# A change to a kernel

A Trainium2 kernel in raw Bass. Each change is traced through the code before it is run; then its result is given, and at the end why.

## The inputs

From the reference program:

~~~python
D_MODEL = 1024
BATCH = 1
SEQ = 256
DEPTH = 2
N_BRANCH = 4
MIX_W = D_MODEL // N_BRANCH
HEAD_DIM = 64
CONV_A_K = 31
NA_HEADS = MIX_W // HEAD_DIM
NA_ROWS = 8
NA_COLS = 16
GRID_W = 64
DIL_HEADS = MIX_W // HEAD_DIM
DIL_PAIRS = ((128, 1), (512, 4), (2048, 16))
SWA_Q_HEADS = MIX_W // HEAD_DIM
SWA_KV_HEADS = SWA_Q_HEADS // 2
SWA_WINDOW = 128
Q_BLOCK = 128
ROPE_THETA = 500000.0
ROPE_DIMS = HEAD_DIM // 4
D_FF = 2816
FFN_CONV_K = 3
EPS = 1e-6
NEG_INF = -1e30
IN_SIZES = (
    N_BRANCH * D_MODEL,
    2 * MIX_W,
    3 * NA_HEADS * HEAD_DIM,
    3 * DIL_HEADS * HEAD_DIM,
    SWA_Q_HEADS * HEAD_DIM,
    2 * SWA_KV_HEADS * HEAD_DIM,
)
N_IN = sum(IN_SIZES)
IN_SPLITS = [int(s) for s in np.cumsum(IN_SIZES)[:-1]]
DEPTH_2 = 1
CHUNK = 128
SSD_INNER = D_MODEL
SSD_HEADDIM = 64
SSD_HEADS = SSD_INNER // SSD_HEADDIM
SSD_GROUPS = 2
SSD_STATE = 128
SSD_CONV = 4
SSD_CONV_DIM = SSD_INNER + 2 * SSD_GROUPS * SSD_STATE
LRU_WIDTH = D_MODEL
LRU_BLOCKS = 4
def setup_inputs(seed=0):
    out = dict(first_inputs(seed))
    for name, value in second_inputs(seed + 1).items():
        if name != "x":
            out[name + "_2"] = value
    return out
def setup_inputs(seed=0):
    import zlib
    import numpy as np
    out = dict(_drawn_inputs(seed))
    spreads = {}
    factors = {'g_mix': 3.23,
     'gate_b': 8.0,
     'a_conv_b': 4.246,
     'a_ln_g': 3.628,
     'a_ln_b': 8.0,
     'na_qn': 8.0,
     'na_kn': 8.0,
     'na_rpb': 3.077,
     'dil_qn': 8.0,
     'dil_kn': 8.0,
     'swa_qn': 8.0,
     'swa_kn': 8.0,
     'swa_sink': 8.0,
     'ffn_conv_b': 4.457,
     'norm_mix_2': 3.556,
     'ssd_conv_b_2': 5.661,
     'ssd_norm_2': 29.068,
     'lru_conv_b_2': 8.386,
     'lru_b_a_2': 35.22,
     'lru_b_i_2': 50.322,
     'norm_ffn_2': 14.743,
     'ffn_conv_b_2': 21.062,
     'norm_final_2': 23.243,
     'ssd_d_2': 64.0}
    for name, (base, spread) in spreads.items():
        noise = np.random.default_rng([zlib.crc32(name.encode()), seed]).standard_normal(out[name].shape)
        drawn = base * np.exp(spread * noise) if base else spread * noise
        out[name] = __import__('jax').numpy.asarray(drawn.astype(out[name].dtype))
    for name, factor in factors.items():
        out[name] = (out[name] * factor).astype(out[name].dtype)
    return out
~~~

## The kernel

This version passes the check below. Parts that the changes do not touch are left out, as marked.

~~~python
from contextlib import ExitStack, contextmanager
import numpy as np
import concourse.bass as bass
from concourse import mybir
F32 = mybir.dt.float32
F32R = mybir.dt.float32r
ALU = mybir.AluOpType
ACT = mybir.ActivationFunctionType
AX = mybir.AxisListType.X
P = 128
T = 256
D = 1024
CH = D // P
# ... lines 14 to 16 left out
RING = 4
# ... lines 18 to 20 left out
QKT = 11
VT = 5
TAPS = 31
FF1 = 2816 // P
GROUP_UNITS = ((4, 5, 4), (5, 1, 4), (10, 1, 4), (15, 2, 2))
GROUP_TILES = (3, 4, 4)
GROUP_KEYS = ((2, 1), (1, 2), (0, 2))
GROUP_ROPE = ((1, 2), (3, 1), (0, 4))
GROUP_AT = (0, 3, 7)
# ... lines 30 to 35 stand in the diff
PAD1 = -UNITS1 % RING
REAL = DEPTH * UNITS1
SWA_TILE = 8
SPARE1, SPARE2 = (2, 3), (3, 0)
BRANCH_AT = (0, 1, 2, 4, 6, 8, 10, 12)
OUT_AT = (3, 5, 7, 9, 11, 13, 14, 15)
BRANCH_ORDER = [*BRANCH_AT[:LAG + 1]] + [k for c in range(CH - LAG - 1) for k in (OUT_AT[c], BRANCH_AT[c + LAG + 1])] + [*OUT_AT[CH - LAG - 1:]]
PIECES = [
# ... lines 44 to 52 left out
P1, NP1 = columns([("g_mix", CH), ("g_ffn", CH), ("gate_b", 4 * CH), ("conv_w", 2 * TAPS), ("conv_b", 2),
                   ("ln_g", 2), ("ln_b", 2), ("qk_g", QKT), ("sink", 4), ("ffn", 8 * FF1)])
# ... lines 55 to 68 left out
K1, NK1 = columns([("hstat", QKT * 2 * QKT), ("hsel", QKT * P), ("perm", P), ("cos", T), ("sin", T),
# ... lines 70 to 74 left out
        self.n, self.loops, self.n_loops, self.last = {}, [], 0, None
# ... lines 76 to 82 left out
    def skip(self, sem, k=1, role="wait"):
        self.n[(sem.name, role)] = self.n.get((sem.name, role), 0) + k * STEP.get(sem.name, 1)
    def next(self, sem, k=1, role="wait"):
        self.skip(sem, k, role)
        return self.value(sem, role)
    def inc(self, sem, k=1):
        self.skip(sem, k, "made")
        self.last = sem
        return k * STEP.get(sem.name, 1)
# ... lines 92 to 97 left out
        before = dict(self.n)
# ... lines 99 to 106 left out
def program(nc, t, per_trip, found, blocks=3):
    with ExitStack() as ctx:
# ... lines 109 to 115 left out
        w_hi = [sb(f"w_hi{s}", D, F32R) for s in range(RING)]
        w_lo = [sb(f"w_lo{s}", D, F32R) for s in range(RING)]
        both = sb("both", 2 * CH * T, F32R)
        h_hi, h_lo = (both, 0), (both, 1)
        y_hi, y_lo = sb("y_hi", 2 * CH * T, F32R), sb("y_lo", 2 * CH * T, F32R)
# ... lines 121 to 124 left out
        A1, NA1 = columns([("gates", 4 * CH * T), ("qk", QKT * T), ("v", 2 * VT * P), ("u", 2 * (T + TAPS - 1)),
# ... lines 126 to 137 left out
        psum = ctx.enter_context(nc.psum_tensor("psum", [P, 8 * 512], F32))
        def a1(name, lo, n):
            return arena[:, A1[name] + lo:A1[name] + lo + n]
# ... lines 141 to 156 left out
        def group_squares(g):
            heads = 2 * GROUP_TILES[g]
            return a1("gates", 16 * T, 1024).rearrange("p (r h d) -> p r h d", r=2, d=HD)[:, :, 0:heads]
        def group_tokens(g, half, lo, n):
            return a1("gates", 20 * T + g % 2 * 1024 + half * 512 + lo, n)
        def head_factors(buf, g):
            return buf[:, 0:4 * QKT].rearrange("p (r h) -> p r h", r=2)[:, :, 2 * GROUP_AT[g]:2 * (GROUP_AT[g] + GROUP_TILES[g])]
# ... lines 164 to 167 left out
        def bank(b, lo=0, n=512):
            return psum[:, b * 512 + lo:b * 512 + lo + n]
        def tok(buf, half, lo=0, n=D):
            return buf[:, half * D + lo:half * D + lo + n]
        def slot(s):
            return bank(4 + s, 0, T)
# ... lines 174 to 177 left out
        heads_sel = y_hi[0:HEADS, CH * T:CH * T + HEADS * P]
        acs_hi, acs_lo = f_hi[0:HEADS, 0:T], f_lo[0:HEADS, 0:T]
        def low_part(k):
            return bank(4 + k, T, T), a1("sc", k * T, T)
# ... lines 182 to 188 left out
        def chunk(buf, c, n=1):
            if isinstance(buf, tuple):
                return part_of(buf, c, 0, T)
            return buf[:, c * T:(c + n) * T] if isinstance(c, int) else buf[:, bass.ds(c * T, n * T)]
        raw_full = [signal(f"raw_full{s}", 16) for s in range(RING)]
        hi_ready, lo_ready = signal("hi_ready"), signal("lo_ready")
        unit_done = signal("unit_done")
        slot_free = signal("slot_free")
        act_free = signal("act_free")
# ... lines 198 to 202 left out
        vec, act_own = signal("vec"), signal("act_own")
# ... lines 204 to 244 left out
        def _(sp):
            d = Desk(sp, "sp", per_trip, found)
            sp.dma_start(common[:, :], t["common"]).then_inc(loaded, d.inc(loaded))
            for q in range(4):
                sp.dma_start(chunk(pre if q < 2 else arena, 2 * (q % 2), 2).rearrange("p (c t) -> p c t", c=2),
# ... lines 250 to 252 left out
            def load_group(at, u, s):
# ... lines 254 to 260 left out
                unit = t["units"][at + first:at + first + step * (n - 1) + 1:step, :, lo:lo + D // n].rearrange("u p c -> p u c")
                sp.dma_start(raw[s][:, :].rearrange("p (u c) -> p u c", u=n), unit).then_inc(raw_full[s], d.inc(raw_full[s]))
            def load(index, s):
                sp.wait_ge(hi_ready, d.next(hi_ready))
                sp.wait_ge(lo_ready, d.next(lo_ready))
                unit = t["units"][index] if isinstance(index, int) else t["units"][bass.ds(index, 1)].rearrange("a p c -> p (a c)")
                sp.dma_start(raw[s][:, :], unit).then_inc(raw_full[s], d.inc(raw_full[s]))
            for s in range(RING):
                load_group(0, RING + s, s)
            sp.dma_start(ck("cos", 0, NK1 - K1["cos"]), t["consts1"][:, K1["cos"]:]).then_inc(consts1_full, d.inc(consts1_full))
            for layer in range(DEPTH):
# ... lines 272 to 278 stand in the diff
                        load_group(at, u, s)
                    else:
                        load(at + order[u], s)
                first, end = layer * UNITS1 + len(order), (layer + 1) * UNITS1
                ahead = -first % RING
# ... lines 284 to 303 left out
        def _(pool):
            d = Desk(pool, "pool", per_trip, found)
            def low(s):
                pool.wait_ge(raw_full[s], d.next(raw_full[s]))
                pool.wait_ge(hi_ready, d.next(hi_ready))
                pool.wait_ge(unit_done, d.next(unit_done, 1, "slot"))
                pool.tensor_tensor(w_lo[s][:, 0:D // 2], raw[s][:, 0:D // 2], w_hi[s][:, 0:D // 2].bitcast(F32), ALU.subtract)
                pool.tensor_tensor(w_lo[s][:, D // 2:D], raw[s][:, D // 2:D], w_hi[s][:, D // 2:D].bitcast(F32), ALU.subtract)\
# ... lines 312 to 318 left out
        def _(act):
            d = Desk(act, "act", per_trip, found)
            units_hi = [0]
            def high(n=1):
                for _ in range(n):
                    if not d.loops and d.n.get((hi_ready.name, "made"), 0) >= total_units:
                        return
                    s = units_hi[0] % RING
                    units_hi[0] += 1
                    act.wait_ge(raw_full[s], d.next(raw_full[s]))
                    act.wait_ge(unit_done, d.next(unit_done, 1, "slot"))
                    act.activation(w_hi[s][:, :], raw[s][:, :], ACT.Copy).then_inc(hi_ready, d.inc(hi_ready))
            def root_mean_square(load):
                act.activation(small[:, 57:58], small[:, 60:61], ACT.Sqrt)
                for half in range(2):
# ... lines 334 to 340 left out
                    act.activation(small[:, 6 + half:7 + half], small[:, 9 + 2 * half:10 + 2 * half], ACT.Sqrt, scale=1.0 / D,
# ... lines 342 to 345 left out
                    act.activation(rows[:, half * P:(half + 1) * P], ident, ACT.Copy, scale=small[:, 4 + half:5 + half])\
                        .then_inc(diag_ready, d.inc(diag_ready))
            def norm(load, gain, ahead=0, new_params=False, beside=0):
# ... lines 349 to 352 left out
                for c in range(CH):
# ... lines 354 to 357 left out
                    act.activation(chunk(h_hi, c), turned_chunk(c), ACT.Copy, scale=prm[:, gain + c:gain + c + 1])\
# ... lines 359 to 361 left out
            def copy_low(k):
                src, dst = low_part(k)
                act.activation(dst, src, ACT.Copy).then_inc(low_out, d.inc(low_out))
            def late_norm(gain, spare, first):
# ... lines 366 to 371 left out
                for c in range(CH):
# ... lines 373 to 376 left out
                    act.activation(chunk(h_hi, c), raw_chunk(c, spare), ACT.Copy, scale=prm[:, gain + c:gain + c + 1])\
# ... lines 378 to 386 left out
                act.activation(small[:, 6:7], small[:, 0:1], ACT.Sqrt, scale=1.0 / D, bias=small[:, 60:61])
                act.activation(small[:, 7:8], small[:, 2:3], ACT.Sqrt, scale=1.0 / D, bias=small[:, 3:4])\
# ... lines 389 to 394 left out
                act.activation(rstd[:, :], bank(2, 0, T), ACT.Copy).then_inc(rows_ready, d.inc(rows_ready))
# ... lines 396 to 407 left out
            def turned_scores(h):
                act.wait_ge(pt_ready, d.next(pt_ready))
                act.activation(a1("pts", h * 512, 512), bank(2), ACT.Copy).then_inc(pts_ready, d.inc(pts_ready))
            def y_high(p):
                act.wait_ge(o_ready, d.next(o_ready))
                act.activation(chunk(y_hi, PIECES[p][4]), bank(3, T, T), ACT.Copy).then_inc(yhi_ready, d.inc(yhi_ready))
# ... lines 414 to 416 left out
            for layer in range(DEPTH):
# ... lines 418 to 423 left out
                act.activation(prm[:, P1["gate_b"]:P1["gate_b"] + 4 * CH], prm[:, P1["gate_b"]:P1["gate_b"] + 4 * CH], ACT.Copy, scale=0.5)\
                    .then_inc(act_own, d.inc(act_own))
                act.wait_ge(d.last, d.made(d.last))
                act.dma_start(a1("bias", 0, 4 * 2 * T), t["bias1"][layer])\
# ... lines 428 to 430 left out
                for k in range(2):
                    high()
                    act.wait_ge(unit_done, d.next(unit_done))
                    act.activation(a1("sg", k * T, T), slot(2 + k), ACT.Sigmoid).then_inc(sg_ready, d.inc(sg_ready))
                act.activation(small[:, 57:58], small[:, 60:61], ACT.Sqrt)
                def spread_gains():
                    act.wait_ge(gain_out, d.next(gain_out))
                    if layer == 0:
                        act.wait_ge(consts1_full, 16)
                        act.wait_ge(gain_out, d.next(gain_out))
                        act.activation(ck("hstat", 0, 4 * ROPE), bank(2, 6 * HD, 4 * ROPE), ACT.Copy).then_inc(act_own, d.inc(act_own))
                    for k, (first, step, n) in enumerate(((0, 3, 2), (4, 1, 2), (1, 5, 2), (7, 1, 2), (9, 1, 2), (2, 1, 1))):
                        rows_of_two = ck("hsel", 0, QKT * P).rearrange("p (t h d) -> p t h d", h=2, d=HD)[:, first:first + step * (n - 1) + 1:step]
                        row = bank(2, k * HD, HD).unsqueeze(1).unsqueeze(1).broadcast_to([P, n, 2, HD])
                        last = act.activation(rows_of_two, row, ACT.Copy, scale=1.0 if k % 2 else SCALE)
                    last.then_inc(gain_ready, d.inc(gain_ready))
                def squares(g):
                    act.wait_ge(unit_done, d.next(unit_done, 4))
                    for half in range(2):
                        act.activation(a1("gates", 16 * T + half * 512, GROUP_TILES[g] * P), group_bank(g, half)[:, 0:GROUP_TILES[g] * P], ACT.Square)\
                            .then_inc(qsq_ready, d.inc(qsq_ready))
                def roots(g):
                    act.wait_ge(qsum_ready, d.next(qsum_ready))
                    act.activation(head_factors(rows, g), head_factors(rows, g), ACT.Sqrt, scale=1.0 / HD, bias=small[:, 60:61])\
                        .then_inc(qsd_ready, d.inc(qsd_ready))
                def queries(g):
                    act.wait_ge(kn_ready, d.next(kn_ready))
                    for half in range(2):
                        lo, n = GROUP_KEYS[g]
                        tiles = slice(0, 4, 3) if lo == 1 else slice(0, 2) if lo else slice(2, 4)
                        last = act.activation(group_tokens(g, half, 0, 512).rearrange("p (t d) -> p t d", d=P)[:, tiles],
                                              group_bank(g, half).rearrange("p (t d) -> p t d", d=P)[:, tiles], ACT.Copy)
                        if GROUP_TILES[g] < 4:
                            last = act.activation(a1("v", (half * VT + VT - 1) * P, P), group_bank(g, half)[:, 3 * P:4 * P], ACT.Copy)
                    last.then_inc(act_free, d.inc(act_free, 2))
                def turned_tiles(b, j, n):
                    act.wait_ge(qt_ready, d.next(qt_ready))
                    act.activation(a1("qk", j * T, n * T), bank(b, 0, n * T), ACT.Copy).then_inc(qk_ready, d.inc(qk_ready))
# ... lines 469 to 483 left out
                for half in range(2):
                    last = act.activation(a1("v", half * VT * P, 4 * P), group_bank(3, half), ACT.Copy)
                last.then_inc(act_free, d.inc(act_free, 2))
                high()
                exps(0, 0)
                turned_tiles(2, GROUP_AT[2], 2)
                gate_tiles = [0]
# ... lines 491 to 498 stand in the diff
                turned_tiles(2, GROUP_AT[2] + 2, 2)
                for p in range(len(PIECES)):
                    more = p + 1 < len(PIECES)
                    high()
                    if p == LN_AT + 1:
                        act.wait_ge(hf_ready, d.next(hf_ready))
                        act.activation(a1("sg", 0, 2 * T), a1("conv", 0, 2 * T), ACT.Square).then_inc(sq_ready, d.inc(sq_ready))
                    if p == LN_AT + 2:
                        act.wait_ge(var_ready, d.next(var_ready))
                        act.activation(rows[:, :], bank(3, 0, T), ACT.Copy).then_inc(var_out, d.inc(var_out))
                    if not more:
                        act.activation(rows[:, :], rows[:, :], ACT.Sqrt, bias=small[:, 60:61]).then_inc(sd_ready, d.inc(sd_ready))
                        act.activation(small[:, 61:62], small[:, 60:61], ACT.Silu)
                    gate()
                    high()
                    turned_scores(0)
                    gate()
                    high()
                    turned_scores(1)
                    gate()
                    high()
                    if more:
                        exps(p + 1, 0)
                    else:
                        for k in range(2):
                            act.wait_ge(hf_ready, d.next(hf_ready))
                            act.activation(a1("sg", k * T, T), a1("conv", k * T, T), ACT.Silu,
                                           bias=prm[:, P1["ln_b"] + k:P1["ln_b"] + k + 1]).then_inc(act_own, d.inc(act_own))
                        act.wait_ge(d.last, d.made(d.last))
                        act.activation(chunk(y_hi, 0, 2), a1("sg", 0, 2 * T), ACT.Copy).then_inc(yhi_ready, d.inc(yhi_ready))
                    y_high(p)
                    gate()
# ... lines 531 to 539 stand in the diff
                        act.wait_ge(mixf_ready, d.next(mixf_ready))
                        act.activation(f_hi[:, b * T + k * n:b * T + (k + 1) * n], home[:, k * n:(k + 1) * n], ACT.Copy)\
# ... lines 542 to 555 stand in the diff
                    copy_low(k)
                def middle(j, b, k):
                    act.wait_ge(sum_ready, d.next(sum_ready))
                    cols = P1["ffn"] + 4 * k
                    at = (lambda o: prm[:, bass.ds(j * 8 + (cols + o), 1)])
                    act.activation(pre[:, (2 * b + k) * T:(2 * b + k + 1) * T], slot(2 * b + k), ACT.Identity,
                                   scale=at(1), bias=at(3)).then_inc(pre_ready, d.inc(pre_ready))
# ... lines 563 to 610 left out
            def next_slot():
                slots[0] += 1
                return (slots[0] - 1) % RING
            def take():
                high()
                act.wait_ge(unit_done, d.next(unit_done))
                return next_slot()
            def middle_tap(dst, tap, bias):
                s = take()
                act.wait_ge(init, 1)
                act.activation(dst, slot(s), ACT.Identity, scale=tap, bias=bias)\
                    .then_inc(pre_ready, d.inc(pre_ready))
            def parts_high(buf, c, src, n=1):
                act.activation(chunk(y_hi, buf * CH + c, n), src, ACT.Copy).then_inc(yhi2_ready, d.inc(yhi2_ready))
# ... lines 625 to 628 left out
            act.activation(p2("b_a", 0, 2 * CH), p2("b_a", 0, 2 * CH), ACT.Copy, scale=0.5).then_inc(act_own, d.inc(act_own))
# ... lines 630 to 635 left out
            act.activation(a2("dt", 0, T, HEADS), slot(s)[0:HEADS, :], ACT.Identity, bias=p2("dt_bias", 0, 1, HEADS))\
# ... lines 637 to 641 left out
            act.activation(small[0:HEADS, 58:59], small[0:HEADS, 58:59], ACT.Copy, scale=-1.0).then_inc(act_own, d.inc(act_own))
# ... lines 643 to 645 left out
            for c in range(SSD_T):
# ... lines 647 to 655 left out
                if c == 10:
                    act.wait_ge(cum_ready, d.next(cum_ready))
                    act.wait_ge(act_own, d.made(act_own))
                    act.activation(a2("dt", T, T, HEADS), bank(2, 0, T)[0:HEADS, :], ACT.Copy, scale=small[0:HEADS, 58:59])\
                        .then_inc(acs_ready, d.inc(acs_ready))
            act.wait_ge(soft_out, d.next(soft_out))
            for k, factor in enumerate((-4.0, 4.0)):
                act.activation(small[:, 24 + CH * k:32 + CH * k], small[:, 16:24], ACT.Copy, scale=factor).then_inc(act_own, d.inc(act_own))
            xbc_silu(SSD_T - 1)
            def decays(b):
                act.wait_ge(conv_done, d.next(conv_done))
                act.wait_ge(act_own, d.made(act_own))
                for c in (2 * b, 2 * b + 1):
                    last = act.activation(a2("xb", c * T, T), a2("r", c * T, T), ACT.Exp, scale=small[:, 24 + c:25 + c], bias=small[:, 24 + c:25 + c])
                last.then_inc(a_ready, d.inc(a_ready))
                for c in (2 * b, 2 * b + 1):
                    last = act.activation(a2("r", c * T, T), a2("r", c * T, T), ACT.Tanh, scale=small[:, 32 + c:33 + c], bias=small[:, 32 + c:33 + c])
                last.then_inc(at_ready, d.inc(at_ready))
            for b in range(4):
                for k in range(4):
# ... lines 676 to 680 left out
                    act.activation(a2(name, c * T, T), slot(next_slot()), ACT.Tanh, scale=0.5, bias=p2(bias, c))\
                        .then_inc(act_free, d.inc(act_free))
# ... lines 683 to 687 left out
            act.activation(acs_hi, a2("dt", T, T, HEADS), ACT.Copy).then_inc(acs_hi_ready, d.inc(acs_hi_ready))
# ... lines 689 to 701 left out
            def gated_branch():
                with d.loop(CH // RING * 2) as _:
                    for k in range(2):
                        act.activation(chunk(pre, k), slot(take()), ACT.Sigmoid).then_inc(act_out, d.inc(act_out))
# ... lines 706 to 708 left out
            for c in range(CH + 2):
                if c < CH:
                    act.activation(a2("merged", c * T, T), slot(take()), ACT.Gelu_apprx_tanh).then_inc(act_free, d.inc(act_free))
# ... lines 712 to 714 left out
                if c in (4, 5):
                    half = slice((c - 4) * D, (c - 3) * D)
                    act.activation(heads_sel[:, half], c2("sel", 0, HEADS * P, HEADS)[:, half], ACT.Copy).then_inc(sel_ready, d.inc(sel_ready))
# ... lines 718 to 725 left out
            for c in range(CH):
                act.activation(chunk(pre, (c + 2) % RING), slot(take()), ACT.Silu).then_inc(act_free, d.inc(act_free))
# ... lines 728 to 738 left out
            def gate_high(c):
                act.activation(a2("xdt", c * T, T), slot(take()), ACT.Silu).then_inc(act_free, d.inc(act_free))
# ... lines 741 to 755 left out
            for c in range(CH):
# ... lines 757 to 761 left out
                act.activation(chunk(pre, c % 2), slot(s), ACT.Sigmoid).then_inc(act_out, d.inc(act_out))
# ... lines 763 to 767 left out
                for y in RET_PARTS[c]:
                    act.wait_ge(prod_ready, d.next(prod_ready))
                    act.activation(chunk(y_hi, y), ar("y", y * T, T), ACT.Copy).then_inc(yhi2_ready, d.inc(yhi2_ready))
# ... lines 771 to 774 left out
            for c in range(CH):
                act.activation(chunk(pre, c % 2), slot(take()), ACT.Sigmoid).then_inc(act_out, d.inc(act_out))
# ... lines 777 to 841 left out
        def _(pe):
            d = Desk(pe, "pe", per_trip, found)
            n_units, n_slots = [0], [0]
            def next_slot():
                s = n_slots[0] % RING
                n_slots[0] += 1
                return s
            def mm3(out, hi, lo, r_hi, r_lo, start, stop, **kw):
                pe.matmul(out, hi, r_hi, start=start, stop=False, **kw)
                pe.matmul(out, lo, r_hi, start=False, stop=False, **kw)
                return pe.matmul(out, hi, r_lo, start=False, stop=stop, **kw)
            def blocks_of(w, k):
                return w[:, k * P:(k + 1) * P]
            def unit():
                s = n_units[0] % RING
                n_units[0] += 1
                pe.wait_ge(lo_ready, d.next(lo_ready))
                return s
# ... lines 860 to 988 left out
            def feed_forward(n):
                pair = []
                for _ in range(2):
                    pair.append((unit(), next_slot()))
                    pe.wait_ge(slot_free, d.next(slot_free))
                for c in range(CH):
                    pe.wait_ge(hlo_ready, d.next(hlo_ready))
                    for s, k in pair:
                        pe.matmul(bank(4 + k), blocks_of(w_hi[s], c), both[:, 2 * c * T:2 * (c + 1) * T], start=(c == 0), stop=False, skip_group_check=True)
                        last = pe.matmul(slot(k), blocks_of(w_lo[s], c), chunk(h_hi, c), start=False, stop=(c == CH - 1), skip_group_check=True)
# ... lines 999 to 1032 left out
            for layer in range(DEPTH):
                turn_norm()
                linear_unit(h_hi, h_lo, hlo_ready)
                for _ in range(3):
                    linear_unit(h_hi, h_lo)
                def group_unit(g, part):
                    s = unit()
                    if part == 0:
                        free = slot_free if g < 2 else act_free
                        pe.wait_ge(free, d.next(free, 2))
                        next_slot(), next_slot()
                    for half in range(2):
                        for c in range(2):
                            at = 2 * part + c, half * P, P
                            n = GROUP_UNITS[g][2]
                            hi, lo = (w[s].rearrange("p (u c x) -> p c u x", u=n, c=2)[:, c] for w in (w_hi, w_lo))
                            last = mm3(group_bank(g, half).rearrange("p (u x) -> p u x", u=n), part_of(h_hi, *at), part_of(h_lo, *at), hi, lo,
# ... lines 1050 to 1056 left out
                def fill():
                    linear_unit(h_hi, h_lo, free=act_free)
# ... lines 1059 to 1078 left out
                pe.wait_ge(act_free, d.value(act_free, "wait", -1))
                turn_tiles(2, (0, 1), 2)
                fill()
                pe.wait_ge(qk_ready, d.next(qk_ready))
                turn_tiles(2, (2, 3), 2)
                for p in range(len(PIECES)):
                    more = p + 1 < len(PIECES)
                    fill()
# ... lines 1087 to 1089 left out
                    fill()
                    pe.wait_ge(pts_ready, d.next(pts_ready))
                    turn_scores(p, 1)
                    if more:
                        scores(p + 1)
                    fill()
# ... lines 1096 to 1100 left out
                    if p == LN_AT + 1:
                        pe.wait_ge(hf_ready, d.next(hf_ready))
                    if p == LN_AT + 2:
                        pe.wait_ge(var_out, d.next(var_out))
# ... lines 1105 to 1111 stand in the diff
                    if p == LN_AT:
                        for k in range(2):
                            last = pe.matmul(bank(3, 0, T), ones256, a1("conv", k * T, T), start=(k == 0), stop=(k == 1))
                        last.then_inc(mean_ready, d.inc(mean_ready))
                    if p == LN_AT + 1:
                        pe.wait_ge(sq_ready, d.next(sq_ready))
# ... lines 1118 to 1124 stand in the diff
                def branch_unit(free):
                    s = unit()
                    pe.wait_ge(free, d.next(free, 2))
                    pair = [next_slot(), next_slot()]
                    for n in range(NG1):
                        o = bank(4 + pair[n // 2], n % 2 * T, T)
                        for c in (2 * n, 2 * n + 1):
                            last = mm3(o, blocks_of(w_hi[s], c), blocks_of(w_lo[s], c), chunk(y_hi, c), chunk(y_lo, c),
                                       c == 2 * n, c == 2 * n + 1)
                    last.then_inc(unit_done, d.inc(unit_done))
                def out_unit(c):
                    s = unit()
# ... lines 1137 to 1144 stand in the diff
                for c in range(CH - LAG - 1, CH - 2):
                    out_unit(c)
                last_two_turning(y_hi, y_lo, 2 * CH - 2, flo_ready)
                feed_forward(FF1 - 2)
                last_two(f_hi, f_lo, 0, flo_ready)
            turn_norm()
            linear_unit(h_hi, h_lo, hlo_ready)
            for _ in range(3):
                linear_unit(h_hi, h_lo)
            def linear_units(n, src_hi=h_hi, src_lo=h_lo):
# ... lines 1155 to 1161 left out
            for _ in range(CH - RING + 1):
                linear_unit(h_hi, h_lo)
            for c in range(SSD_T):
                linear_unit(h_hi, h_lo, free=None if c == 3 else slot_free)
# ... lines 1166 to 1175 left out
            y1_hi, y1_lo = y_hi[:, CH * T:2 * CH * T], y_lo[:, CH * T:2 * CH * T]
# ... lines 1177 to 1179 left out
            for b in range(4):
                s = unit()
                for k in range(4):
                    o = slot(next_slot())
                    free = act_free if b and k < 3 else slot_free
                    pe.wait_ge(free, d.next(free))
                    for c in range(2):
                        last = mm3(o, blocks_of(w_hi[s], 2 * k + c), blocks_of(w_lo[s], 2 * k + c),
                                   chunk(y1_hi, 2 * b + c), chunk(y1_lo, 2 * b + c), c == 0, c == 1)
# ... lines 1189 to 1198 left out
                linear_unit(h_hi, h_lo, free=act_free)
            linear_unit(h_hi, h_lo, free=act_free)
            linear_unit(h_hi, h_lo, free=act_free)
# ... lines 1202 to 1208 left out
            linear_unit(h_hi, h_lo, free=act_free)
            linear_unit(h_hi, h_lo)
            def gated_branch(free=slot_free):
                linear_unit(h_hi, h_lo, free=free)
                pe.wait_ge(ylo2_ready, d.next(ylo2_ready, CH))
                linear_unit(y_hi, y_lo, free=free)
                linear_unit(h_hi, h_lo, free=free)
                linear_unit(y_hi, y_lo, free=free)
                with d.loop((CH - 2) // 2) as _:
                    for _ in range(2):
                        linear_unit(h_hi, h_lo)
                        linear_unit(y_hi, y_lo)
            for c in range(CH):
                linear_unit(h_hi, h_lo, free=slot_free if c < RING else act_free)
            gated_branch(act_free)
# ... lines 1224 to 1243 left out
            for k in range(CH + 1):
# ... lines 1245 to 1250 left out
                if k == CH:
                    linear_unit(h_hi, h_lo)
# ... lines 1253 to 1261 left out
            for c in range(CH):
                if c:
                    linear_unit(h_hi, h_lo, free=slot_free if c < RING else act_free)
# ... lines 1265 to 1340 left out
        def _(dve):
# ... lines 1342 to 1373 left out
            def add_low(k):
                dve.wait_ge(low_out, d.next(low_out))
                dve.tensor_tensor(slot(k), slot(k), low_part(k)[1], ALU.add).then_inc(vec, d.inc(vec))
            def scale_sum(k):
                dve.tensor_tensor(slot(k), slot(k), rstd[:, :], ALU.mult).then_inc(sum_ready, d.inc(sum_ready))
# ... lines 1379 to 1392 left out
            def late_norm(gain, spare):
                def h_low(c):
                    dve.wait_ge(hhi_ready, d.next(hhi_ready))
                    dve.scalar_tensor_tensor(chunk(h_lo, c), raw_chunk(c, spare), prm[:, gain + c:gain + c + 1], chunk(h_hi, c).bitcast(F32), ALU.mult, ALU.subtract)\
# ... lines 1397 to 1413 left out
            def product(b, up, gate, homes, freed):
                n = T // len(homes)
                pieces = [(home[:, k * n:(k + 1) * n], slice(k * n, (k + 1) * n)) for k, home in enumerate(homes)]
                for here, part in pieces:
                    dve.tensor_tensor(here, up[:, part], gate[:, part], ALU.mult).then_inc(mixf_ready, d.inc(mixf_ready))
                for here, part in pieces:
                    dve.wait_ge(fhi_ready, d.next(fhi_ready))
                    dve.tensor_tensor(chunk(f_lo, b)[:, part], here, chunk(f_hi, b)[:, part].bitcast(F32), ALU.subtract)\
# ... lines 1422 to 1425 left out
            def tap(i):
                for k in range(2):
                    u = a1("u", k * (T + TAPS - 1) + i, T)
# ... lines 1429 to 1435 left out
                    dve.scalar_tensor_tensor(a1("conv", k * T, T) if last else bank(3, k * T, T), u, prm[:, w:w + 1], bank(3, k * T, T), ALU.mult, ALU.add)\
                        .then_inc(conv_ready if last and k else vec, d.inc(conv_ready if last and k else vec))
            def softmax_scores(p):
                q_tile = PIECES[p][0]
                for h in range(2):
                    c = 16 * (p % 2) + 8 * h
                    if p < 2:
                        bias = a1("bias", (2 * p + h) * 512, 512)
# ... lines 1444 to 1446 left out
                    for r in range(2):
                        at = r * 2 * QKT + 2 * TILE_AT[q_tile] + h
# ... lines 1449 to 1460 left out
            def weights(p, h):
# ... lines 1462 to 1469 left out
                dve.tensor_tensor(a1("sc", (2 * (p % 2) + h) * 512, 512).rearrange("p (r k) -> p r k", r=2), bank(h).rearrange("p (r k) -> p r k", r=2),
                                  small[:, c + 4:c + 6].to_broadcast([P, 2, T]), ALU.mult).then_inc(sc_ready, d.inc(sc_ready))
            def y_low(p):
                dve.wait_ge(yhi_ready, d.next(yhi_ready))
                cy = PIECES[p][4]
                dve.tensor_tensor(chunk(y_lo, cy), bank(3, T, T), chunk(y_hi, cy).bitcast(F32), ALU.subtract)\
                    .then_inc(ylo_ready, d.inc(ylo_ready))
            dve.memset(zero[:, :].bitcast(F32), 0.0).then_inc(vec, d.inc(vec))
            dve.memset(a1("u", 0, 2 * (T + TAPS - 1)), 0.0).then_inc(vec, d.inc(vec))
# ... lines 1479 to 1491 left out
            for layer in range(DEPTH):
                norm(P1["g_mix"], new_params=True)
                for k in range(2):
                    dve.wait_ge(sg_ready, d.next(sg_ready))
                    lo = k * (T + TAPS - 1) + TAPS // 2
# ... lines 1497 to 1503 stand in the diff
                        i = next(taps, None)
                        if i is not None:
                            tap(i)
                def gained(g):
# ... lines 1508 to 1513 left out
                def rope(g):
# ... lines 1515 to 1517 left out
                    other = [a1("pts", half * 8 * ROPE, heads * ROPE).rearrange("p (h d) -> p h d", d=ROPE) for half in range(2)]
# ... lines 1519 to 1559 left out
                for p in range(len(PIECES)):
                    if p + 1 < len(PIECES):
                        softmax_scores(p + 1)
                    else:
# ... lines 1564 to 1566 left out
                        for k in range(2):
                            dve.scalar_tensor_tensor(a1("conv", k * T, T), a1("conv", k * T, T), prm[:, P1["ln_g"] + k:P1["ln_g"] + k + 1], rstd[:, :], ALU.mult, ALU.mult)\
# ... lines 1569 to 1571 left out
                    else:
                        dve.wait_ge(yhi_ready, d.next(yhi_ready))
                        dve.tensor_tensor(chunk(y_lo, 0, 2), a1("sg", 0, 2 * T), chunk(y_hi, 0, 2).bitcast(F32), ALU.subtract)\
                            .then_inc(ylo_ready, d.inc(ylo_ready))
                    y_low(p)
                    if p + 1 < len(PIECES):
                        weights(p + 1, 1)
                    if p == LN_AT:
                        dve.wait_ge(mean_ready, d.next(mean_ready))
# ... lines 1581 to 1590 stand in the diff
                    dve.scalar_tensor_tensor(part, gat[:, 0:512], 1.0, one, ALU.add, ALU.mult).then_inc(vec, d.inc(vec))
                    dve.scalar_tensor_tensor(two, gat[:, 512:1024], 1.0, two, ALU.add, ALU.mult).then_inc(vec, d.inc(vec))
                    dve.wait_ge(d.last, d.made(d.last))
                    dve.tensor_tensor(part[:, T:2 * T], two[:, T:2 * T], part[:, T:2 * T], ALU.add).then_inc(vec, d.inc(vec))
                    dve.tensor_tensor(two[:, 0:T], two[:, 0:T], part[:, 0:T], ALU.add).then_inc(vec, d.inc(vec))
                    dve.wait_ge(d.last, d.made(d.last))
                    dve.tensor_tensor(two[:, 0:T], two[:, 0:T], part[:, T:2 * T], ALU.add).then_inc(mixf_ready, d.inc(mixf_ready))
                    dve.wait_ge(fhi_ready, d.next(fhi_ready))
                    dve.scalar_tensor_tensor(chunk(y_lo, CH + c), two[:, 0:T], 0.5, chunk(y_hi, CH + c).bitcast(F32), ALU.mult, ALU.subtract)\
                        .then_inc(flo_ready, d.inc(flo_ready))
# ... lines 1601 to 1608 stand in the diff
                late_norm(P1["g_ffn"], SPARE1)
                def ffn(j, b, first=False, last=False):
                    at = (lambda k, o: prm[:, bass.ds(j * 8 + (P1["ffn"] + 4 * k + o), 1)])
                    buf = [pre[:, (2 * b + k) * T:(2 * b + k + 1) * T] for k in range(2)]
                    up = 2 * b + 1
                    here = bank(3, 0, T) if first else low_part(up)[0]
                    def first_tap(k):
                        dve.wait_ge(pre_ready, d.next(pre_ready))
                        dve.scalar_tensor_tensor(buf[k][:, 1:T], slot(2 * b + k)[:, 0:T - 1], at(k, 0), buf[k][:, 1:T], ALU.mult, ALU.add)\
                            .then_inc(vec, d.inc(vec))
                    def last_tap(k, dst, done):
                        dve.scalar_tensor_tensor(dst[:, 0:T - 1], slot(2 * b + k)[:, 1:T], at(k, 2), buf[k][:, 0:T - 1], ALU.mult, ALU.add)\
# ... lines 1621 to 1660 left out
            def next_slot():
                slots[0] += 1
                return (slots[0] - 1) % RING
            def take():
                dve.wait_ge(unit_done, d.next(unit_done))
                return next_slot()
            def shifted_taps(dst, s, name, c, per, taps, final):
                dve.wait_ge(pre_ready, d.next(pre_ready))
                for k in range(1, taps):
                    if k > 1:
                        dve.wait_ge(d.last, d.made(d.last))
                    dve.scalar_tensor_tensor(dst[:, k:T], slot(s)[:, 0:T - k], p2(name, c * per + (taps - 1 - k)), dst[:, k:T], ALU.mult, ALU.add)\
# ... lines 1673 to 1709 left out
            def parts_low(buf, c, src, n=1):
                dve.wait_ge(yhi2_ready, d.next(yhi2_ready))
                dve.tensor_tensor(chunk(y_lo, buf * CH + c, n), src, chunk(y_hi, buf * CH + c, n).bitcast(F32), ALU.subtract)\
# ... lines 1713 to 1721 left out
            next_slot()
# ... lines 1723 to 1740 left out
            for b in range(4):
                dve.wait_ge(act_free, d.next(act_free, 4))
# ... lines 1743 to 1745 left out
                two = 2 * b * T, 2 * T
# ... lines 1747 to 1756 left out
                dve.tensor_copy(a2("qk", b * T, T), slot(s)).then_inc(slot_free, d.inc(slot_free))
                dve.wait_ge(a_ready, d.next(a_ready))
                dve.tensor_tensor(bank(2 + b % 2), a2("xb", *two), a2("xb", *two), ALU.mult).then_inc(vec, d.inc(vec))
# ... lines 1760 to 1763 left out
            for q in range(4):
                s = take()
                dve.tensor_copy(a2("qk", (RING + q) * T, T), slot(s)).then_inc(slot_free, d.inc(slot_free))
# ... lines 1767 to 1781 left out
            for c in range(CH):
                d.skip(unit_done)
                next_slot()
                dve.wait_ge(act_free, d.next(act_free))
# ... lines 1786 to 1825 left out
            for c in range(CH):
                d.skip(unit_done)
                next_slot()
                dve.wait_ge(act_free, d.next(act_free))
# ... lines 1830 to 1843 left out
            for h in range(RET_H):
# ... lines 1845 to 1847 left out
                dve.wait_ge(act_free, d.next(act_free, 2))
# ... lines 1849 to 2047 left out
def block2_layout(a):
    w = a["w_in_2"][0]
    o = np.cumsum([0, 1024, 1536, 16, 1024, 1024, 512, 512, 1024, 1024, 3072])
    z, xbc, dt, ly, lx, qk, v, g, gates = (cols(w, np.arange(lo, hi)) for lo, hi in (
# ... lines 2052 to 2103 left out
~~~

## The check

Each version is built for the chip and then run in the instruction-level simulator with its race detector on. The run must end, and the outputs must be finite and agree with the reference within bounds. A version can fail by a data race, a semaphore race, a deadlock, NaN or inf, wrong values, a read of memory that it has not written, or a refusal by the build. The simulator fills memory that was never written with NaN and refuses most reads of bytes that still belong to an earlier tile. The race detector takes semaphore waits and drains, with what follows from them, as order. Queue order serves between TensorE's matmuls and transposes, except in the row-tile case below; on another engine it does not order a compute instruction's write after an earlier compute instruction's read, whatever the distance. It also counts as data races, when nothing orders them, two engines on one PSUM bank and 32-partition quadrant, reads included; two matmuls from different row tiles of one tiling mode into one bank and quadrant; and two Pool instructions in which different Q7 cores both read or both write the same 16 partitions, the cores being counted from each operand's start partition. A wait on an engine's compute instruction covers its earlier compute instructions. Most reads of SBUF or PSUM bytes last written under another tensor's name are refused, padding included.

## Change 1, to the kernel above

~~~diff
--- before.py
+++ after.py
@@ -30,6 +30,7 @@
 TILE_AT = {0: 0, 5: 1, 10: 2, 1: 3, 2: 4, 3: 5, 4: 6, 6: 7, 7: 8, 8: 9, 9: 10}
 LAG = 3
 LN_AT = 2
+LATE_GATES = 2
 SCALE = 0.125
 UNITS1 = 4 + QKT + VT + 4 * CH + 2 * CH + 3 * FF1
 UNITS_BEFORE = 4 + QKT + VT
@@ -272,7 +273,8 @@
                 at = layer * (UNITS1 + PAD1)
                 mixed = UNITS_BEFORE + 4 * CH
                 done = 0 if layer else 2 * RING
-                order = list(range(mixed)) + [mixed + k for k in BRANCH_ORDER]
+                branches = [mixed + k for k in BRANCH_ORDER]
+                order = list(range(mixed - 2)) + branches[:2] + [mixed - 2, branches[2], mixed - 1] + branches[3:]
                 for u in range(done, len(order)):
                     s = (layer * UNITS1 + u) % RING
                     if RING <= u < UNITS_BEFORE:
@@ -491,8 +493,9 @@
                 def gate():
                     g = gate_tiles[0]
                     gate_tiles[0] += 1
+                    late = g - 4 * CH + LATE_GATES
                     act.wait_ge(unit_done, d.next(unit_done))
-                    act.activation(a1("gates", g * T, T), slot((UNITS_BEFORE + g) % RING), ACT.Tanh, scale=0.5,
+                    act.activation(a1("gates", g * T, T), slot((UNITS_BEFORE + g) % RING) if late < 0 else bank(late, 0, T), ACT.Tanh, scale=0.5,
                                    bias=prm[:, P1["gate_b"] + g:P1["gate_b"] + g + 1]).then_inc(act_free, d.inc(act_free))
                 gate()
                 exps(0, 1)
@@ -531,9 +534,7 @@
                     high()
                     if more:
                         exps(p + 1, 1)
-                    gate()
-                high()
-                gate()
+                        gate()
                 def feed_high(b, *homes):
                     n = T // len(homes)
                     for k, home in enumerate(homes):
@@ -542,14 +543,26 @@
                             .then_inc(fhi_ready, d.inc(fhi_ready))
                 def mixed_high(c):
                     act.wait_ge(mixf_ready, d.next(mixf_ready))
-                    act.activation(chunk(y_hi, CH + c), bank(5 + 2 * (c % 2), 0, T), ACT.Copy, scale=0.5)\
+                    act.activation(chunk(y_hi, CH + c), bank(7 - 2 * (c % 2), 0, T), ACT.Copy, scale=0.5)\
                         .then_inc(fhi_ready, d.inc(fhi_ready))
+                mixed_high(0)
                 high()
-                for c in range(CH):
-                    high(1 if c < 4 else 2)
+                d.skip(unit_done, 2)
+                gate()
+                high()
+                mixed_high(1)
+                high()
+                mixed_high(2)
+                d.skip(unit_done)
+                gate()
+                high(2)
+                mixed_high(3)
+                high()
+                for c in range(4, CH):
+                    high(2)
                     mixed_high(c)
                 high(2)
-                d.skip(unit_done, 2 * CH)
+                d.skip(unit_done, 2 * CH - 3)
                 late_norm(P1["g_ffn"], SPARE1, (0, 1))
                 def taken_low(k):
                     act.wait_ge(unit_done, d.next(unit_done))
@@ -1105,7 +1118,8 @@
                     pe.wait_ge(pts_ready, d.next(pts_ready))
                     attend(p)
                     fill()
-                    fill()
+                    if more:
+                        fill()
                     if p in (LN_AT, LN_AT + 1):
                         pe.wait_ge(yhi_ready, d.value(yhi_ready, "wait", -1))
                         pe.wait_ge(ylo_ready, d.value(ylo_ready, "wait", -1))
@@ -1118,7 +1132,6 @@
                         for k in range(2):
                             last = pe.matmul(bank(3, 0, T), ones256, a1("sg", k * T, T), start=(k == 0), stop=(k == 1))
                         last.then_inc(var_ready, d.inc(var_ready))
-                fill()
                 d.skip(hf_ready, 2)
                 pe.wait_ge(yhi_ready, d.next(yhi_ready, 2))
                 pe.wait_ge(ylo_ready, d.next(ylo_ready, 2))
@@ -1137,8 +1150,17 @@
                     pe.wait_ge(flo_ready, d.next(flo_ready))
                     token_rows(s, y_hi, y_lo, CH + c, 0, first=(c == 0))
                     token_rows(s, y_hi, y_lo, CH + c, 1, first=(c == 0)).then_inc(unit_done, d.inc(unit_done))
+                def late_gate(b):
+                    s = unit()
+                    for c in range(CH):
+                        last = mm3(bank(b, 0, T), blocks_of(w_hi[s], c), blocks_of(w_lo[s], c), chunk(h_hi, c), chunk(h_lo, c), c == 0, c == CH - 1)
+                    last.then_inc(unit_done, d.inc(unit_done))
                 for c in range(LAG + 1):
                     branch_unit(act_free if c < 2 else slot_free)
+                    if c in (1, 2):
+                        late_gate(c - 1)
+                next_slot(), next_slot()
+                pe.wait_ge(act_free, d.next(act_free, LATE_GATES))
                 for c in range(LAG + 1, CH):
                     out_unit(c - LAG - 1)
                     branch_unit(slot_free)
@@ -1497,7 +1519,7 @@
                     dve.tensor_tensor(a1("u", lo, T), slot(k), a1("sg", k * T, T), ALU.mult)\
                         .then_inc(slot_free if k else vec, d.inc(slot_free if k else vec, RING if k else 1))
                 dve.wait_ge(slot_free, d.made(slot_free))
-                d.skip(unit_done, RING + QKT + VT + 4 * CH)
+                d.skip(unit_done, RING + QKT + VT + 4 * CH - LATE_GATES)
                 taps = iter(range(TAPS))
                 def conv_taps(n):
                     for _ in range(n):
@@ -1581,10 +1603,10 @@
                         for k in range(2):
                             dve.tensor_tensor(a1("conv", k * T, T), a1("conv", k * T, T), bank(3, 0, T), ALU.subtract)\
                                 .then_inc(hf_ready if k else vec, d.inc(hf_ready if k else vec))
-                dve.wait_ge(act_free, d.next(act_free, 8 + 4 * CH))
+                dve.wait_ge(act_free, d.next(act_free, 8 + 4 * CH - LATE_GATES))
                 def mix(c):
                     b = c % 2
-                    one, two = bank(4 + 2 * b), bank(5 + 2 * b)
+                    one, two = bank(6 - 2 * b), bank(7 - 2 * b)
                     gat = a1("gates", c * 4 * T, 4 * T)
                     part = a1("sc", b * 512, 512)
                     dve.wait_ge(unit_done, d.next(unit_done))
@@ -1601,8 +1623,10 @@
                     dve.wait_ge(d.last, d.made(d.last))
                     dve.sem_inc(slot_free, d.inc(slot_free, 2))
                 for c in range(CH):
+                    if c == CH - 1:
+                        dve.wait_ge(act_free, d.next(act_free, LATE_GATES))
                     mix(c)
-                    if LAG <= c < CH - 1:
+                    if c in (1, 2) or LAG <= c < CH - 1:
                         d.skip(unit_done, 1)
                 d.skip(unit_done, LAG - 1)
                 d.skip(unit_done, 1)
~~~

### Trace

1. Hunks in order.
   - `LATE_GATES = 2`.
   - SP: `order` becomes units 0..49, b0, b1, gate 30, b2, gate 31, b3, then the rest.
   - ACT `gate()`: tiles 30 and 31 are read from `bank(0)` and `bank(1)`.
   - ACT loop tail: the last piece's fifth gate and the trailing `high(); gate()` go.
   - ACT `mixed_high`: bank `5 + 2*(c%2)` becomes `7 - 2*(c%2)`. The calls are unrolled for c = 0..3 with late gates and `unit_done` skips between them.
   - PE: the last piece has one `fill()` less, and the fill after the loop goes.
   - PE: `late_gate(b)` is new, as are two bare `next_slot()` calls and a wait on `act_free` by 2, all before the out/branch loop.
   - DVE: `unit_done` skip and `act_free` wait are each 2 less. `mix` moves to banks `6-2b`, `7-2b`. A wait on `act_free` by 2 precedes `mix(7)`, and skips follow c = 1, 2.

2. Does the load order match PE consumption? `mixed` = 20 + 32 = 52. BRANCH_ORDER is 0,1,2,4,3,6,5,8,7,10,9,12,11,13,14,15, that is b0 b1 b2 b3 o0 b4 o1 b5 o2 b6 o3 b7 o4..o7. New positions are b0=50, b1=51, gate 30=52, b2=53, gate 31=54, b3=55, o0=56, b4=57. PE calls `branch_unit` for c = 0..3 and `late_gate(c - 1)` after c = 1 and 2, the same sequence. They agree.

3. Gate counts. The old PE did 1 fill + 5 per piece + 1 = 32, so there are 6 pieces. New: 1 + 30 - 1 = 30. ACT: 1 + 30 - 1 = 30 in the loop, then two late ones. `late = g - 32 + 2` gives 0 and 1 for g = 30, 31, matching `late_gate(0)` and `late_gate(1)`.

4. ACT `unit_done` values, relative to this layer: 50 after 30 gates. `skip(2)` then a gate waits for 53, which is unit 52. `skip(1)` then a gate waits for 55, which is unit 54. `skip(2 * CH - 3)` = 13 gives 68; formerly 52 + 16 = 68. Equal.

5. Does ACT split weights far enough ahead? Old tail highs: 1 + 1 + 4 + 8 + 2 = 16. New: 1 + 1 + 1 + 2 + 1 + 8 + 2 = 16. Let H be the last unit split by the end of the piece loop; its exact value depends on left-out lines. The old code's needs bound it to about 51..54. Gate 30 needs unit 52 and H+1 are split. `mixed_high(2)` needs 53 with H+3. Gate 31 needs 54 with H+3. `mixed_high(3)` needs 55 with H+5. Each holds from H = 51. Upward, a split of unit u needs unit u-4 done: H+5 needs H+1 ≤ 55, b3, which needs only mix(1). No cycle appears.

6. DVE counts. The skip ends at 50; mix(0) waits 51, mix(1) 52, skip to 53, mix(2) 54 (unit 53), skip to 55, mix(3) 56 (unit 55), skip to 57, mix(4) 58 (unit 57). These agree with step 2. Gates 28..31 belong to mix(7), whose added `act_free` wait covers the late two.

7. PE `act_free`: 30 fills, then b0 +2 covers gates 26, 27 and b1 +2 covers 28, 29. The last +2 covers gates 30, 31 before the out units accumulate. Banks 0 and 1 held scores last; DVE `weights` reads them into `sc` with `sc_ready`. The PE lines that wait for it are partly left out, so this is only partly closed; `attend(5)` awaiting `pts_ready` rests on the transposes of those weights.

8. Slots, the counter `n_slots` modulo 4. Gate g is read from `slot((UNITS_BEFORE + g) % RING)` = slot g%4, so the counter is 0 at the first fill. After 30 fills it is 2.
   - b0: `pair = [next_slot(), next_slot()]` = 2, 3, banks 6, 7. mix(0) reads 6, 7. Agrees.
   - b1: slots 0, 1, banks 4, 5. mix(1) reads 4, 5. Agrees.
   - b2: 2, 3. b3: 0, 1. Both agree. `late_gate` takes no slot. The counter is now 2 again.

9. What do the bare `next_slot(), next_slot()` do here? They move the counter from 2 to 0. b4 then gets slots 0, 1, banks 4 and 5. Yet `mix(4)` has b = 0 and reads `bank(6)`, `bank(7)`, and `mixed_high(4)` reads bank 7. b5 gets banks 6, 7 while mix(5) reads 4, 5; b6 and b7 are crossed likewise.

10. Could a left-out line restore the parity? `out_unit` shows only `s = unit()`, the `flo_ready` wait and two `token_rows` calls. Had o0 moved the counter by 2, the old b4 would have gone to banks 6, 7 against the old `mix(4)` on 4, 5. So it moves it by 0 modulo 4. The two extra steps do restore 0 for the feed-forward pairs afterwards (2 + 16 + 2 = 20, 0 modulo 4), but they come before b4..b7.

11. What orders b4's writes? b4 waits `slot_free` by 2, whose increments so far are mix(0) for b2, mix(1) for b3, and now mix(2). So b4 may start when mix(2) ends. Banks 4, 5 hold b3's result, which `mix(3)` reads and rewrites after mix(2) on DVE. Nothing on PE waits for mix(3): of `mix`'s signals, o0 waits only for `flo_ready` of c = 0.

12. Might the split of unit 57 order it by accident? It comes on ACT as H+6 down to H+3. Only for H = 51 does it follow `mixed_high(3)`. Even then mix(3)'s last instruction, which reads `two[:, 0:T]` in bank 5 to write `y_lo` and waits on `fhi_ready`, runs concurrently with whatever follows that copy. b4 writes bank 5 with no wait on that read. The race exists for every H. The Trainium skill's PSUM page states that TensorE writing and VectorE reading one bank and quadrant at once is a collision.

13. Next: b5 goes to banks 6, 7 once mix(3) releases, while mix(4), started by b4's `unit_done`, works in 6, 7 on leftovers from mix(2). That is a second unordered pair, and the values would also be wrong for c = 4..7. The wait counts still balance, so no hang is forced.

14. Ranking: the unordered PE write of b4 into banks 4/5 against DVE mix(3) is met first. Wrong mixed values follow only if the race went unreported. The forecast is a data race on PSUM.

Verdict before the run: it fails with a data race (chance of passing: 3 in 100).

### Result

The version failed with a data race.

~~~text
PsumBankConflict: PSUM bank conflict (core 0): PE WRITE(psum) and the earlier DVE READ(psum) both use PSUM bank 4, partitions 0-31, and nothing orders them: the earlier instruction is DVE instruction #224 and engine PE is only synchronized with DVE instructions through #223.
Prior Instruction I-12099 : DVE TensorScalarPtr wait:S[unit_done]>=60 out=[dt.float32@arena_set+14396:[[22496, 128], [1, 512]]] in=[dt.float32@arena_set+3072:[[22496, 128], [1, 512]], 1, dt.float32@psum_set+2048:[[4096, 128], [1, 512]]] op0=AluOpType.add reverse0=False op1=AluOpType.mult reverse1=False apply_transpose=False is_tensor_scalar_addr=False is_scalar_tensor_tensor=True is_tensor_tensor_scan=False negate_second_output=False  update:S[vec]++1
Current Instruction I-5135 :  PE Matmult wait:S[slot_free]>=14 out=[dt.float32@psum_set+2048:[[4096, 128], [1, 256]]] in=[dt.float32r@y_hi_set:[[4096, 128], [1, 256]], dt.float32r@w_hi1_set:[[1024, 128], [1, 128]]] start_tensor_calc=True stop_tensor_calc=False tile_size=(128, 128) tile_position=(0, 0) 
~~~

## Trying a fix

Steps 9 to 11 found it: the bare `next_slot(), next_slot()` precede b4. The PE Matmult waiting `slot_free` >= 14 is b4 writing bank 4; DVE instruction #224, waiting `unit_done` >= 60, is mix(3) reading bank 4, while PE is synchronized only through #223. The skip belongs after b7.

~~~diff
--- before.py
+++ after.py
@@ -1160,9 +1160,9 @@
                     if c in (1, 2):
                         late_gate(c - 1)
-                next_slot(), next_slot()
                 pe.wait_ge(act_free, d.next(act_free, LATE_GATES))
                 for c in range(LAG + 1, CH):
                     out_unit(c - LAG - 1)
                     branch_unit(slot_free)
+                next_slot(), next_slot()
                 for c in range(CH - LAG - 1, CH - 2):
                     out_unit(c)
~~~

b4 and b6 now take banks 6 and 7, b5 and b7 take 4 and 5, as `mix` and `mixed_high` read them, so each `slot_free` wait covers the last user of its pair. The counter still reaches 0 before `feed_forward`. Its first pair reuses banks 4 and 5 after mix(7), beyond its own `slot_free` count, but `hlo_ready` and the out units' `flo_ready` likely order that. Left-out turning code, and its use of spare banks, is the remaining risk. Chance of passing: 85 in 100.

The patched version passed the check.

The run confirms that the moved calls cure the fault, though nothing was run on a chip. They add no wait and keep both late gates. The first feed-forward pair still takes banks 4 and 5 while its own `slot_free` waits count the release of mix(6), which frees banks 6 and 7. The printed `feed_forward` waits for `hlo_ready` before its first matmul, and `h_low` in `late_norm` follows mix(7) on DVE. The try's `hlo_ready` and `flo_ready` order still rests partly on left-out lines, as its "likely" admits; the run reported no fault there.

## Why change 1 failed

A `slot_free` wait counts releases and names no bank, so one that counts on by 2 for each pair, as in `branch_unit`, protects its write only while PE takes slots in the order in which `mix` frees them. This follows from `branch_unit` and `mix`. Before the change, 32 fills left the counter at 0, and every branch unit's pair was its `mix` call's. The PSUM page of the Trainium skill makes the overlap a hardware error; b4 could also overwrite the b3 result before mix(3) has read it (not run on a chip).

The trace in hindsight. The forecast was right. Steps 9 to 11 decided it: the slot parity, then the release that b4 waits for.

Step 5 does not show its "bound it to about 51..54". In the old code the last gate needs unit 51 after one `high()`, which alone gives only H >= 50, and H = 50 would stall new gate 30 on unit 52. The passing run settles that H is at least 51. The message, with PE ordered only through #223, speaks against H = 51, where unit 57's split follows `mixed_high(3)`.

The values in steps 4 and 6 count units only. The message shows mix(3) waiting for `unit_done` >= 60, not 56 (its `gat` operand at `arena_set+3072` is `c*4*T` for c = 3), so left-out lines likely add 4 before it; the agreement found in step 6 is not affected.

Step 7 rested on left-out waits for banks 0 and 1; the passing run shows no fault there. The second pair in step 13 was never reached. The patched version lacks it, since b5 and mix(5) both use banks 4 and 5.

To carry over. When a change takes units out of a rotating PSUM slot sequence or adds bare counter steps, count the slot for each later producer and compare it with the bank its consumer names and with the banks that the awaited release frees. Where the release frees other banks and comes before the last use of the write's own bank, another wait or a higher count must order the write after that use.
